# A change to a kernel

A Trainium2 kernel in raw Bass. Each change is traced through the code before it is run; then its result is given, and at the end why.

## The inputs

From the reference program:

~~~python
D_MODEL = 1024
BATCH = 1
SEQ = 256
DEPTH = 1
DEC_BATCH = 8
DEC_SEQ = 4
PAST_LEN = 1024
PAGE_SIZE = 128
CONV_CH = D_MODEL // 2
CONV_K = 3
N_HEADS = 8
N_KV_HEADS = 2
GROUP = N_HEADS // N_KV_HEADS
HEAD_DIM = 64
CMP_STRIDE = 16
CMP_LEN = 2 * CMP_STRIDE
CMP_HIDDEN = 2 * HEAD_DIM
SEL_BLOCK = 64
SEL_TOPN = 16
WINDOW = 512
BAND_BLOCK = 128
Q_BLOCK = 128
ROPE_THETA = 10000.0
PEER_HEADS = 8
PEER_NKEYS = 128
PEER_EXPERTS = PEER_NKEYS * PEER_NKEYS
PEER_QDIM = 256
PEER_HALF = PEER_QDIM // 2
PEER_TOPK = 16
PEER_BLOCK = 128
RMS_EPS = 1e-6
NEG = -1e30
FORCE_BONUS = 1e4
Q_W = N_HEADS * HEAD_DIM
KV_W = N_KV_HEADS * HEAD_DIM
IN_SIZES = (CONV_CH, CONV_CH, CONV_CH, Q_W, KV_W, KV_W, KV_W, KV_W, KV_W, KV_W, 3 * N_HEADS, 2 * D_MODEL)
IN_WIDTH = sum(IN_SIZES)
kernel_name = 'hybrid_shortconv_nsa_peer_step'
~~~

The reference program's inputs, by name, type and shape:

~~~text
x_prompt: float32 [1, 256, 1024]
x_sample: float32 [8, 4, 1024]
cache_cmp_k: float32 [1, 80, 128, 2, 64]
cache_cmp_v: float32 [1, 80, 128, 2, 64]
cache_slc_k: float32 [1, 80, 128, 2, 64]
cache_slc_v: float32 [1, 80, 128, 2, 64]
cache_win_k: float32 [1, 8, 512, 2, 64]
cache_win_v: float32 [1, 8, 512, 2, 64]
state_conv: float32 [1, 8, 2, 512]
page_table: int32 [8, 8]
norm_mix: float32 [1, 1024]
w_in: float32 [1, 1024, 4888]
conv_w: float32 [1, 3, 512]
cmp_pos_k: float32 [1, 32, 64]
cmp_w1_k: float32 [1, 32, 64, 128]
cmp_b1_k: float32 [1, 128]
cmp_w2_k: float32 [1, 128, 64]
cmp_pos_v: float32 [1, 32, 64]
cmp_w1_v: float32 [1, 32, 64, 128]
cmp_b1_v: float32 [1, 128]
cmp_w2_v: float32 [1, 128, 64]
q_norm: float32 [1, 64]
k_norm_cmp: float32 [1, 64]
k_norm_slc: float32 [1, 64]
k_norm_win: float32 [1, 64]
w_out_conv: float32 [1, 512, 1024]
w_out_nsa: float32 [1, 512, 1024]
w_o: float32 [1, 1024, 1024]
norm_ffn: float32 [1, 1024]
peer_wq: float32 [1, 1024, 2048]
peer_sub_keys: float32 [1, 8, 2, 128, 128]
peer_u: float32 [1, 16384, 1024]
peer_v: float32 [1, 16384, 1024]
~~~

## The kernel

This version passes the check below. Parts that the changes do not touch are left out, as marked.

~~~python
from contextlib import ExitStack
import numpy as np
import concourse.bass as bass
from concourse import mybir
D = 1024
SEQ = 256
NB = 8
NQ = 4
PAST = 1024
PAGE = 128
NPOOL = 80
NH, NG, R = 8, 2, 4
HD = 64
STRIDE = 16
WINDOW = 512
BLK = 64
NSEL = 17
PH, PK, PTOP = 8, 128, 16
EPS = 1e-6
NEG = -1e30
P = 128
NS = NB * NQ
NT = SEQ + NS
KC = D // P
TILES = [(0, P), (P, P), (2 * P, NS)]
QKV = 12 * HD + 4 * NG * HD + 3 * NH
PIECES = [(0, 512), (512, 512), (1024, QKV - 1024)]
PAGES = PAST // PAGE
SETB = 4
SCALE = HD ** -0.5
RING = 4
HALF = PK // 2
GT = 9
VBANK = (4, 5, 6, 7)
# ... lines 35 to 39 left out
ALU = mybir.AluOpType
ACT = mybir.ActivationFunctionType
AX = mybir.AxisListType
C_KC, C_VC, C_VS, C_NG = 768, 896, 1024, 1280
W_TOK, W_CONV, W_MG, W_YC, W_YN, W_O, W_Q, W_U, W_V, W_END = 0, 12, 24, 40, 44, 48, 56, 72, 200, 328
def columns(parts):
    at, out = 0, {}
    for name, n in parts:
        out[name] = (at, at + n)
        at += n
    return out, at
CONST, NCONST = columns([("iota", P), ("ident", P), ("ones", P), ("cos", 3 * HD), ("sin", 3 * HD), ("causal", 2 * P),
                         ("cmpmask", 32), ("newmask", 2 * NS), ("winmask", NQ), ("ov", NSEL), ("forced", NSEL),
                         ("jp1", NSEL), ("rep", 2 * P), ("gsel", NH), ("iota16", PTOP)])
SMALL, NSMALL = columns([("norm_mix", KC), ("norm_ffn", KC), ("conv_w", 12), ("b1", 2), ("pos", 32),
                         ("state", 4 * NB * 2), ("gain", 12 * HD), ("kcgain", HD), ("w2", 2 * HD)])
ARENA = PK * NT
AR, USED = columns([("a", 10752), ("b", 6984), ("qnT", 1024), ("qrT", 1024), ("qbn", 256), ("qbr", 256), ("ksT", NT),
                    ("kwT", NT), ("z", 4 * NT), ("oT", 4 * NT), ("up", 4 * 258), ("us", 4 * NB * 6), ("vnew", 768),
                    ("kcT", 4 * P + 16), ("vc", 9 * P), ("sec", 256), ("hid", 256), ("kcn", 5 * P),
                    ("vset", 6144), ("kring", 1536), ("xcp", 512), ("rr", 2 * NT)])
assert USED <= ARENA, (USED, ARENA)
UP0 = HALF * NT
RT, USED = columns([("qq", 16 * NT), ("sub", 2048), ("sp", 3 * 2048), ("lv", 256), ("li", 256), ("lf", 256),
                    ("tv", 128), ("ti", 128), ("ab", 256), ("abf", 256), ("gi", 9 * P), ("z8", 16), ("rr", 2 * NT)])
RT["cand"], RT["eq"] = (0, 2048), (2048, 4096)
assert USED <= HALF * NT, USED
STATS = NCONST + NSMALL
LISTS, HOT = P, P + 3 * NT
AUX = max(STATS + 96 + 9 * NH + 8, HOT + GT * (P + HALF))
UNITS = [(t, v) for v in range(2) for t in range(5)]
PAGED = [u for u, (t, v) in enumerate(UNITS) if t < 4]
def staged(i):
    return 2 * (i - W_Q)
def program(nc, A, O):
    with ExitStack() as ctx:
        def sb(name, shape, dt=F32):
            return ctx.enter_context(nc.sbuf_tensor(name, shape, dt))
        def sem(name):
            return ctx.enter_context(nc.semaphore(name))
        ps = ctx.enter_context(nc.psum_tensor("ps", [P, 8, 512], F32))
        aux = sb("aux", [P, AUX])
        cst, sml = aux[:, 0:NCONST], aux[:, NCONST:STATS]
        ring = sb("ring", [P, RING, 1024])
        xT = sb("xT", [P, KC, NT])
        mov_hi, mov_lo = sb("mov_hi", [P, KC, NT], F32R), sb("mov_lo", [P, KC, NT], F32R)
        w_hi, w_lo = sb("w_hi", [P, 2, 512], F32R), sb("w_lo", [P, 2, 512], F32R)
        ptab = sb("ptab", [1, 64], I32)
# ... lines 88 to 94 left out
        def C(name, n=P):
            a, b = CONST[name]
            return cst[0:n, a:b]
        def M(name):
            a, b = SMALL[name]
            return sml[:, a:b]
        def ar(name, lo=0, n=None):
            a, b = AR[name]
            return arena[:, a + lo:(b if n is None else a + lo + n)]
        def rt(name):
            a, b = RT[name]
            return arena[:, UP0 + a:UP0 + b]
        def over(x, axis, n):
            y = x.unsqueeze(axis)
            shape = list(y.shape)
            shape[axis] = n
            return y.broadcast_to(shape)
        ident = C("ident")
        rr = ar("rr").rearrange("p (i n) -> p i n", i=2)
        rr2 = rt("rr").rearrange("p (i n) -> p i n", i=2)
        h2 = arena[:, 0:KC * NT].rearrange("p (k n) -> p k n", k=KC)
        ptok = ar("b", 0, 3 * QKV).rearrange("p (t c) -> p t c", t=3)
        qn = ar("b", 3 * QKV, 768)
        qr = ar("b", 3 * QKV + 768, 768)
        tmpq = ar("b", 3 * QKV + 1536, 768)
        xsq = ar("b", 0, KC * NT).rearrange("p (k n) -> p k n", k=KC)
        xsq2 = ar("vset", 0, KC * NT).rearrange("p (k n) -> p k n", k=KC)
        mg = ar("b", 0, 16 * NT).rearrange("p (k n) -> p k n", k=16)
        mt = ar("b", 16 * NT, NT)
# ... lines 124 to 145 left out
            def __missing__(self, name):
                self[name] = sem(name)
                return self[name]
        S = Sems()
        ring_in = [sem(f"ring_in{i}") for i in range(RING)]
        def link_on(eng, s):
            count = [0]
            def link(ins):
                count[0] += 1
                ins.then_inc(s, 1)
                eng.wait_ge(s, count[0])
            return link
        flat_x = xT[:, :, :].rearrange("p k n -> p (k n)")
        kplaces = [[x[:, 512 * h:512 * h + 512] for h in range(3)] for x in (ar("kring"), ar("qnT", 0, 2048), flat_x)]
        kplaces.append([ar("qnT", 1536, 512), ar("xcp"), flat_x[:, 1536:2048]])
        def load_chunks(eng, i):
            t, v = UNITS[PAGED[i]]
            if i >= 3:
                eng.wait_ge(S["comp_mm"], PAGED[i - 3] + 1)
            for j in range(16):
                page = eng.value_load(ptab[0:1, 16 * t + j:16 * t + j + 1], min_val=0, max_val=NPOOL - 1)
                eng.dma_start(xc[:, i % 3, j, :, :, :].rearrange("p k g c -> p (k g c)"),
                              A["cache_cmp_" + "kv"[v]][bass.ds(page, 1)].rearrange("o p c -> (o p) c")).then_inc(S[f"xc_in{i % 6}"], 16)
# ... lines 169 to 178 left out
            for p in range(4):
                at = b * PAGES + 4 * h + p
                page = eng.value_load(ptab[0:1, at:at + 1], min_val=0, max_val=NPOOL - 1)
                eng.dma_start(kplaces[b % 4][h][:, p * P:(p + 1) * P], A["cache_slc_k"][bass.ds(page, 1)].rearrange("o p c -> (o p) c"))\
                    .then_inc(S[f"k_in{b % 4}_{h}"], 16)
        block = ctx.enter_context(nc.Block())
        def slot_ready(eng, i):
            eng.wait_ge(ring_in[i % RING], 16 * (i // RING + 1))
        @block.sync
        def _(sp):
            for i in range(4):
                sp.dma_start(xT[:, 2 * i:2 * i + 2, :], A["xT"][:, 2 * i:2 * i + 2, :]).then_inc(S[f"x_in{i}"], 16)
            sp.dma_start(cst[:, :], A["consts"]).then_inc(S["consts_in"], 16)
            sp.dma_start(sml[:, :], A["smalls"]).then_inc(S["smalls_in"], 16)
            def load(i):
                if i >= W_Q + RING:
                    sp.wait_ge(S["lo_ready"], 2 + staged(i - RING + 1))
                elif i >= RING:
                    sp.wait_ge(S["slots_used"], i - RING + 1)
                if i < W_CONV:
                    w = PIECES[i // 4][1]
                    sp.dma_start(ring[:, i % RING, 0:2 * w], A[f"wtok{i // 4}"][i % 4]).then_inc(ring_in[i % RING], 16)
                    return
                src = A["wT"][i - W_CONV] if i < W_YC else A["wout"][i - W_YC]
                sp.dma_start(ring[:, i % RING, :], src).then_inc(ring_in[i % RING], 16)
            for i in range(W_CONV):
                load(i)
                if i == RING - 1:
                    sp.dma_start(ar("a", 0, 4096), A["w1"]).then_inc(S["w1_in"], 16)
                    sp.wait_ge(S["ptab_in"], 16)
                    load_chunks(sp, 0)
                if i == 2 * RING - 1:
                    load_keys(sp, 0, 1)
                    load_keys(sp, 0, 2)
            for i in range(W_CONV, W_U):
                if i == W_MG:
                    load_chunks(sp, 4)
                if i == W_MG + RING:
                    load_chunks(sp, 6)
                load(i)
                if i == W_YN - 1:
                    for b in range(1, NB):
                        load_keys(sp, b, 1)
                        load_keys(sp, b, 2)
                if i == W_O - 1:
                    sp.wait_ge(S["k_scored"], 3 * NB)
                    sp.dma_start(xT[:, :, :], A["xT"]).then_inc(S["x_again"], 16)
                if i == W_Q - 1:
                    sp.dma_start(rt("sub"), A["sub"]).then_inc(S["sub_in"], 16)
            with sp.Fori(0, PK // RING) as it:
                for s in range(RING):
                    sp.wait_ge(S["lo_ready"], it * (2 * RING) + (2 + staged(W_U - RING + s + 1)))
                    sp.dma_start(ring[:, s, :], A["uT"][bass.ds(it * RING + s, 1)].rearrange("o p c -> (o p) c")).then_inc(ring_in[s], 16)
            with sp.Fori(0, PK // RING) as it:
                for s in range(RING):
                    sp.wait_ge(S["lo_ready"], it * (2 * RING) + (2 + staged(W_V - RING + s + 1)))
                    sp.dma_start(ring[:, s, :], A["v"][bass.ds(it * RING + s, 1)].rearrange("o p c -> (o p) c")).then_inc(ring_in[s], 16)
            for q in range(2):
                sp.wait_ge(S["y_ready"], 3 + q)
                sp.dma_start(O["yT"][:, 4 * q:4 * q + 4, :], xT[:, 4 * q:4 * q + 4, :]).then_inc(S["y_out"], 16)
            sp.wait_ge(S["y_out"], 32)
        @block.gpsimd
        def _(pool):
            pool.memset(ar("qbn"), 0.0).then_inc(S["u_free"], 2)
            pool.memset(ar("qbr"), 0.0).then_inc(S["hi_used"], 2)
            pool.memset(up[:, :, 0:2], 0.0).then_inc(S["w_free"], 1)
            pool.memset(hid[:, 0:128], 0.0).then_inc(S["lo_used"], 2)
            pool.memset(hid[:, 128:256], 0.0).then_inc(S["lo_ready"], 2)
            pool.memset(zero16[:, :], 0.0).then_inc(S["zeroed"], 1)
            pool.dma_start(ptab[:, :], A["pages"]).then_inc(S["ptab_in"], 16)
            pool.wait_ge(S["ptab_in"], 16)
            def load_values(s):
                for b4 in range(SETB):
                    b = SETB * s + b4
                    for p in range(PAGES):
                        page = pool.value_load(ptab[0:1, b * PAGES + p:b * PAGES + p + 1], min_val=0, max_val=NPOOL - 1)
                        pool.dma_start(vset[s][:, (b4 * 8 + p) * P:(b4 * 8 + p + 1) * P],
                                       A["cache_slc_v"][bass.ds(page, 1)].rearrange("o p c -> (o p) c")).then_inc(S[f"v_in{s}"], 16)
                    pool.dma_start(vset[s][:, 4096 + b4 * 512:4096 + (b4 + 1) * 512].rearrange("p (t c) -> p t c", t=4),
                                   A["cache_win_v"][b].rearrange("(t p) c -> p t c", p=P)).then_inc(S[f"v_in{s}"], 16)
            load_chunks(pool, 1)
            load_keys(pool, 0, 0)
            load_values(0)
            for i in (3, 5, 7):
                load_chunks(pool, i)
            for v in range(2):
                pool.dma_start(O[["wk", "wv"][v]][:, 0:WINDOW - NQ, :], A["cache_win_" + "kv"[v]][:, NQ:WINDOW, :])\
                    .then_inc(S["win_kept"], 16)
            pool.wait_ge(S["comp_mm"], 10)
            load_values(1)
            for b in range(1, NB):
                load_keys(pool, b, 0)
            pool.wait_ge(S["win_kept"], 32)
            def split_low(s, n, it=None, step=0):
                at = lambda c: c if it is None else it * step + c
                for h in range(2):
                    pool.wait_ge(S["hi_ready"], at(n + h + 1))
                    pool.wait_ge(S["lo_used"], at(n + h + 1))
                    pool.tensor_tensor(w_lo[:, h, :], ring[:, s, h * 512:(h + 1) * 512], w_hi[:, h, :].bitcast(F32), ALU.subtract)\
                        .then_inc(S["lo_ready"], 1)
            with pool.Fori(0, (W_END - W_Q) // RING) as it:
                for s in range(RING):
                    split_low(s, 2 * s, it, 2 * RING)
        @block.scalar
        def _(act):
            for i in range(4):
                act.wait_ge(S[f"x_in{i}"], 16)
                act.activation(xsq[:, 2 * i:2 * i + 2, :], xT[:, 2 * i:2 * i + 2, :], ACT.Square).then_inc(S["x_squared"], 1)
            act.wait_ge(S["x_var"], 1)
            act.activation(rr[:, 1, :], rr[:, 0, :], ACT.Sqrt).then_inc(S["x_std"], 1)
            act.wait_ge(S["ptab_in"], 16)
            load_chunks(act, 2)
            for p, (c0, w) in enumerate(PIECES):
                act.wait_ge(S["slots_used"], 4 * (p + 1))
                for t, (n0, n) in enumerate(TILES):
                    act.activation(ptok[0:n, t, c0:c0 + w], ps[0:n, 3 * (p % 2) + t, 0:w], ACT.Copy).then_inc(S["tok_copied"], 1)
            def copy_cc(c):
                act.wait_ge(S["slots_used"], W_CONV + 3 * c + 1)
                if c:
                    act.wait_ge(S["u_ready"], c)
                act.activation(rr[:, 1, :], ps[:, 5, 0:NT], ACT.Copy).then_inc(S["cc_copied"], 1)
            for t, (n0, n) in enumerate(TILES):
                act.wait_ge(S["qk_var"], t + 1)
# ... lines 302 to 346 left out
            for u, (t, v) in enumerate(UNITS):
# ... lines 348 to 356 left out
                if u:
                    act.wait_ge(S["comp_out"], u)
                L = 64 if t < 4 else 16
                view = lambda x: x[:, 0:2 * n].rearrange("p (g c) -> p g c", c=L)[:, :, 0:L - 1]
                act.activation(view(hid), view(sec), ACT.Gelu, bias=bias[:, v:v + 1]).then_inc(S["hid_ready"], 1)
                act.wait_ge(S["comp_out"], u + 1)
                if v == 0:
                    act.activation(kcn[0:n, t, :], ps[0:n, 5, 0:P], ACT.Copy).then_inc(S["cmp_copied"], 1)
                elif t < 4:
                    act.activation(vc[0:64, 2 * t:2 * t + 2, :], ps[0:64, 5, 0:256].rearrange("p (b c) -> p b c", b=2), ACT.Copy)\
                        .then_inc(S["cmp_copied"], 1)
                else:
                    act.activation(vc[0:16, 8, :], ps[0:16, 5, 0:P], ACT.Copy).then_inc(S["cmp_copied"], 1)
                if u == 6:
                    for t in range(5):
                        n = P if t < 4 else 16
                        act.wait_ge(S["kcn_turned"], t + 1)
                        act.activation(kcT[:, t * P:t * P + n], ps[:, 6 + t % 2, 0:n], ACT.Copy).then_inc(S["kcT_copied"], 1)
            for u in range(4):
                qt, g = u // 2, u % 2
                nk = P * (qt + 1)
                for c in range(4):
                    i = 4 * u + c
                    act.wait_ge(S["slots_used"], W_MG + i + 1)
                    act.activation(mg[:, i, :], ps[:, 6 + i % 2, 0:NT], ACT.Exp, scale=-1.0).then_inc(S["mg_exp"], 1)
                    if c == 0:
# ... lines 383 to 396 left out
            def sample_exps(s):
                act.wait_ge(S["sc_max"], s + 1)
                act.activation(sc[:, 1600:1663], sc[:, 1600:1663], ACT.Exp, bias=st[:, 2:3], accum_out=st[:, 10:11]).then_inc(S["sc_exp"], 1)
                act.wait_ge(S["ss_max"], s + 1)
                act.activation(sc[:, 0:1056], sc[:, 0:1056], ACT.Exp, bias=st[:, 0:1], accum_out=st[:, 8:9])
                act.activation(sc[:, 1056:1600], sc[:, 1056:1600], ACT.Exp, bias=st[:, 1:2], accum_out=st[:, 9:10]).then_inc(S["ss_exp"], 1)
            def copy_weights(s):
                act.wait_ge(S["sp_turned"], s + 1)
                act.activation(pT[:, 0:1024], ps[:, 0:2, :].rearrange("p b c -> p (b c)"), ACT.Copy).then_inc(S["spT_act"], 1)
            def copy_heads(s):
                act.wait_ge(S["so_mm"], s + 1)
                for g in range(NG):
                    for r in range(R):
                        last = act.activation(
                            oT[64 * g:64 * g + 64, r, SEQ + 16 * s:SEQ + 16 * s + 16].rearrange("p (b q) -> p b q", b=SETB),
                            ps[64 * g:64 * g + 64, 7, 0:P].rearrange("p (b g q r) -> p b g q r", b=SETB, g=NG, q=NQ)[:, :, g, :, r], ACT.Copy)
                last.then_inc(S["so_copied"], 1)
# ... lines 414 to 418 left out
            copy_heads(1)
            for k in range(KC):
                act.wait_ge(S["x1_ready"], k + 1)
                act.activation(xsq2[:, k, :], xT[:, k, :], ACT.Square).then_inc(S["x_squared"], 1)
            act.wait_ge(S["x_var"], 2)
            act.activation(rr2[:, 1, :], rr2[:, 0, :], ACT.Sqrt).then_inc(S["x_std"], 1)
            for k in range(0, KC, 2):
                act.wait_ge(S["h2_normed"], k // 2 + 1)
                act.activation(mov_hi[:, k:k + 2, :], h2[:, k:k + 2, :], ACT.Copy).then_inc(S["h2_high"], 1)
            def split_high(i, it=None):
                n = staged(i)
                at = lambda c, step: c if it is None else it * step + c
                act.wait_ge(ring_in[i % RING], at(16 * (i // RING + 1), 16))
                for h in range(2):
                    act.wait_ge(S["hi_used"], at(n + h + 1, 2 * RING))
                    act.wait_ge(S["lo_ready"], at(n + h + 1, 2 * RING))
                    act.activation(w_hi[:, h, :], ring[:, i % RING, h * 512:(h + 1) * 512], ACT.Copy).then_inc(S["hi_ready"], 1)
            def copy_query(i):
                act.wait_ge(S["lo_used"], 2 + staged(W_Q + i + 1))
                act.activation(rt("qq")[:, i * NT:(i + 1) * NT], ps[:, i % 2, 0:NT], ACT.Copy).then_inc(S["qq_copied"], 1)
# ... lines 439 to 449 left out
            def gelus(it, j0, ahead=RING):
                for s in range(RING):
                    if s < ahead:
                        split_high(W_U + j0 + s + 1, it)
                    act.wait_ge(S["lo_used"], it * (2 * RING) + (2 + staged(W_U + j0 + s + 1)))
                    act.activation(arena[:, bass.ds((it * RING + (j0 + s)) * NT, NT)], ps[:, s % 2, 0:NT], ACT.Gelu).then_inc(S["u_free"], 1)
# ... lines 456 to 468 left out
            for q in range(4):
                if q == 2:
                    act.wait_ge(S["w_free"], 1 + 64)
                with act.Fori(0, 8) as it:
                    for s in range(RING):
                        act.wait_ge(S["lo_used"], it * (2 * RING) + (2 + staged(W_V + 32 * q + s - RING + 1)))
                        act.activation(mov_hi[:, 2 * s:2 * s + 2, :].rearrange("p j n -> p (j n)"),
                                       arena[:, bass.ds((it * 8 + (HALF * (q // 2) + 2 * s)) * NT, 2 * NT)], ACT.Copy)\
                            .then_inc(S["mov_high"], 1)
                        split_high(W_V + 32 * q + s, it)
        @block.vector
        def _(dve):
            link = link_on(dve, S["dve_order"])
            def mean_square(rr):
                dve.tensor_scalar(rr[:, 0, :], ps[:, 0, 0:NT], 1.0 / D, EPS, ALU.mult, ALU.add).then_inc(S["x_var"], 1)
            def scaled(out, k, gain, rr):
                return dve.scalar_tensor_tensor(out=out[:, k, :], in0=xT[:, k, :], scalar=gain[:, k:k + 1], in1=rr[:, 0, :],
                                                op0=ALU.mult, op1=ALU.mult)
            dve.wait_ge(S["smalls_in"], 16)
            dve.wait_ge(S["consts_in"], 16)
            dve.wait_ge(S["x_sumsq"], 1)
            mean_square(rr)
            dve.wait_ge(S["x_std"], 1)
            link(dve.reciprocal(rr[:, 0, :], rr[:, 1, :]))
            for k in range(KC):
                last = scaled(xT, k, M("norm_mix"), rr)
            last.then_inc(S["h_ready"], 1)
            dve.wait_ge(S["zeroed"], 1)
            dve.tensor_copy(us[:, :, :, 0:2], M("state").rearrange("p (k b n) -> p k b n", k=4, b=NB))
            heads = lambda x: x.rearrange("p (h d) -> p h d", d=HD)
            def head_rows(t, n):
                dve.wait_ge(S["tok_copied"], 3 + t + 1)
                if t:
                    dve.wait_ge(S["qk_turned"], t)
                    dve.wait_ge(S["k_rows_out"], 32 * t)
                qk = ptok[0:n, t, 0:768]
                link(dve.tensor_tensor(tmpq[0:n, :], qk, qk, ALU.mult))
                link(dve.tensor_reduce(st[0:n, 0:12], heads(tmpq[0:n, :]), AX.X, ALU.add))
                dve.tensor_scalar(st[0:n, 0:12], st[0:n, 0:12], 1.0 / HD, EPS, ALU.mult, ALU.add).then_inc(S["qk_var"], 1)
# ... lines 508 to 518 left out
            def conv(c):
                dve.wait_ge(S["cc_copied"], c + 1)
                dve.wait_ge(S["slots_used"], W_CONV + 3 * c + 2)
                dve.tensor_tensor(up[:, c, 2:258], ps[:, 6, 0:SEQ], rr[:, 1, 0:SEQ], ALU.mult)
                dve.tensor_tensor(us[:, c, :, 2:6], ps[:, 6, SEQ:NT].rearrange("p (b n) -> p b n", b=NB),
                                  rr[:, 1, SEQ:NT].rearrange("p (b n) -> p b n", b=NB), ALU.mult).then_inc(S["u_ready"], 1)
                dve.wait_ge(S["u_ready"], c + 1)
                z_p, z_s = zT[:, c, 0:SEQ], zT[:, c, SEQ:NT].rearrange("p (b n) -> p b n", b=NB)
# ... lines 527 to 546 left out
            for u, (t, v) in enumerate(UNITS):
# ... lines 548 to 550 left out
                L = 64 if t < 4 else 16
# ... lines 552 to 570 left out
            for u in range(4):
# ... lines 572 to 580 left out
                link(dve.tensor_scalar(st[:, 8:12], st[:, 8:12], NEG / 10, None, ALU.max))
                dve.tensor_tensor(cs, cs, over(st[:, 8:12], 2, 16), ALU.subtract).then_inc(S["pc_shift"], 1)
                s8 = sc[:, 0:8 * nk].rearrange("p (i c) -> p i c", c=nk)
                scores = ps[:, 0:2 * (qt + 1), :].rearrange("p b c -> p (b c)").rearrange("p (i c) -> p i c", c=nk)
# ... lines 585 to 614 left out
            def y_product(slot, m):
                if m % 2:
                    dve.wait_ge(S["slots_used"], slot + m // 2 + 1)
                else:
                    dve.wait_ge(S["y_even"], (4 if slot == W_YN else 0) + m // 2 + 1)
            def gate_conv(chunks):
                for m in chunks:
                    y_product(W_YC, m)
                    dve.tensor_tensor(mg[:, m, :], ps[:, 4 + m % 2, 0:NT], mg[:, m, :], ALU.mult).then_inc(S["yc_used"], 1)
# ... lines 624 to 669 left out
            gate_conv((6, 7))
            for m in range(KC):
                y_product(W_YN, m)
                if m:
                    dve.wait_ge(S["merged"], m)
                link(dve.tensor_tensor(mt, ps[:, 4 + m % 2, 0:NT], mg[:, 8 + m, :], ALU.mult))
                dve.tensor_tensor(mg[:, m, :], mg[:, m, :], mt, ALU.add).then_inc(S["merged"], 1)
            dve.wait_ge(S["x_again"], 16)
            for m in range(KC):
                dve.wait_ge(S["slots_used"], W_O + m + 1)
                dve.tensor_tensor(xT[:, m, :], xT[:, m, :], ps[:, 2 + m % 2, 0:NT], ALU.add).then_inc(S["x1_ready"], 1)
            dve.wait_ge(S["x_sumsq"], 2)
            mean_square(rr2)
            dve.wait_ge(S["x_std"], 2)
            link(dve.reciprocal(rr2[:, 0, :], rr2[:, 1, :]))
            for k in range(KC):
                last = scaled(h2, k, M("norm_ffn"), rr2)
                if k % 2:
                    last.then_inc(S["h2_normed"], 1)
            for k in range(0, KC, 2):
                two = slice(k, k + 2)
                dve.wait_ge(S["h2_high"], k // 2 + 1)
                dve.tensor_tensor(mov_lo[:, two, :], h2[:, two, :], mov_hi[:, two, :].bitcast(F32), ALU.subtract).then_inc(S["h2_split"], 1)
            for t, (n0, n) in enumerate(TILES):
                sp, cand, eq = (rt(x)[0:n, :] for x in ("sp", "cand", "eq"))
                sp = sp[:, t * 2048:(t + 1) * 2048]
                lv, li, lf, tv, ti, ab, abf, z8 = (rt(x)[0:n, :] for x in ("lv", "li", "lf", "tv", "ti", "ab", "abf", "z8"))
                gi = rt("gi")[0:n, 3 * P * t:3 * P * (t + 1)]
                def top16(groups, width, src, val, idx):
                    for half in range(2):
                        for i in range(groups):
                            last = dve.max(out=val[:, 16 * i + 8 * half:16 * i + 8 * half + 8], in_=src[:, i * width:(i + 1) * width])
                        link(last)
                        for i in range(groups):
                            last = dve.max_index(out=idx[:, 16 * i + 8 * half:16 * i + 8 * half + 8],
# ... lines 705 to 719 left out
                link(dve.tensor_copy(z8[:, 0:8], t3[:, :, 0]))
                dve.tensor_tensor(t3, t3, over(z8[:, 0:8], 2, PTOP), ALU.subtract).then_inc(S["top_shift"], 1)
                u = ti.bitcast(U32)
                dve.tensor_scalar(ab[:, 0:P].bitcast(U32), u, 4, None, ALU.logical_shift_right)
# ... lines 724 to 742 left out
            def one_hots(it, g, half, g0):
                for x in range(GT):
                    n = it * (2 * GT) + ((g0 + g) * GT + x)
                    dve.tensor_scalar(oh[:, x, 0:P], C("iota"), i1T[:, bass.ds(n, 1)], None, ALU.is_equal)
                    last = dve.tensor_scalar(oh[:, x, P:P + HALF], C("iota")[:, HALF * half:HALF * half + HALF],
                                             i2T[:, bass.ds(n, 1)], gT[:, bass.ds(n, 1)], ALU.is_equal, ALU.mult)
                last.then_inc(S["oh_ready"], 1)
            def weigh(it, g, half, g0):
                dve.wait_ge(S["route_mm"], it * 2 + (32 * half + g0 + g + 1))
                w = arena[:, HALF * half * NT:HALF * (half + 1) * NT].rearrange("p (j n) -> p n j", n=NT)[:, bass.ds(it * (2 * GT) + (g0 + g) * GT, GT), :]
                dve.tensor_tensor(w, ps[:, 2:4, :].rearrange("p b c -> p (b c)")[:, 0:GT * HALF].rearrange("p (n j) -> p n j", n=GT),
                                  w, ALU.mult).then_inc(S["w_free"], 1)
            def split_moving(it, q, s):
                dve.wait_ge(S["mov_high"], it * RING + (32 * q + s + 1))
                dve.tensor_tensor(mov_lo[:, 2 * s:2 * s + 2, :].rearrange("p j n -> p (j n)"),
                                  arena[:, bass.ds((it * 8 + (HALF * (q // 2) + 2 * s)) * NT, 2 * NT)],
                                  mov_hi[:, 2 * s:2 * s + 2, :].rearrange("p j n -> p (j n)").bitcast(F32), ALU.subtract)\
                    .then_inc(S["mov_ready"], 1)
            dve.wait_ge(S["u_free"], 2 + HALF)
# ... lines 762 to 766 left out
            for q in range(4):
# ... lines 768 to 777 left out
                for m in range(4):
                    x = xT[:, 4 * (q % 2) + m, :]
                    last = dve.tensor_tensor(x, x, ps[:, VBANK[m], 0:NT], ALU.add)
                last.then_inc(S["y_ready"], 1)
        @block.tensor
        def _(pe):
            def project(i, bank, rhs, n=KC, at=0):
                slot_ready(pe, i)
                for k in range(n):
                    last = pe.matmul(ps[:, bank, 0:NT], ring[:, i % RING, at + k * P:at + (k + 1) * P], rhs[:, k, :],
                                     start=(k == 0), stop=(k == n - 1))
                return last
            def square_sum(x, k):
                return pe.matmul(ps[:, 0, 0:NT], C("ones"), x[:, k, :], start=(k == 0), stop=(k == KC - 1))
            pe.wait_ge(S["consts_in"], 16)
            for k in range(KC):
                pe.wait_ge(S["x_squared"], k // 2 + 1)
                last = square_sum(xsq, k)
            last.then_inc(S["x_sumsq"], 1)
            pe.wait_ge(S["h_ready"], 1)
            for p, (c0, w) in enumerate(PIECES):
                if p == 2:
                    pe.wait_ge(S["tok_copied"], 3)
                for i in range(4):
                    slot_ready(pe, 4 * p + i)
                    for kk in range(2):
                        k = 2 * i + kk
                        for t, (n0, n) in enumerate(TILES):
                            last = pe.matmul(ps[0:n, 3 * (p % 2) + t, 0:w], xT[:, k, n0:n0 + n],
                                             ring[:, (4 * p + i) % RING, kk * w:(kk + 1) * w], start=(k == 0), stop=(k == KC - 1))
                    last.then_inc(S["slots_used"], 1)
            def conv_chunks(c):
                if c == 0:
                    pe.wait_ge(S["tok_copied"], 6)
                else:
                    pe.wait_ge(S["cc_copied"], c)
                project(W_CONV + 3 * c, 5, xT).then_inc(S["slots_used"], 1)
                if c:
                    pe.wait_ge(S["u_ready"], c)
                project(W_CONV + 3 * c + 1, 6, xT).then_inc(S["slots_used"], 1)
                if c:
                    pe.wait_ge(S["z_ready"], c)
                project(W_CONV + 3 * c + 2, 7, xT).then_inc(S["slots_used"], 1)
            def comp_in(u):
                t, v = UNITS[u]
                if u == 0:
                    pe.wait_ge(S["w1_in"], 16)
                if t < 4:
                    i = PAGED.index(u)
                    pe.wait_ge(S[f"xc_in{i % 6}"], 256 * (i // 6 + 1))
                if u >= 2:
                    pe.wait_ge(S["hid_sum"], u - 1)
                for half in range(2):
                    for k in range(8):
                        if t < 4:
                            src = xc[:, i % 3, :, k, :, :].rearrange("p j g c -> p g j c")
                            dst = ps[:, 3 + u % 2, 256 * half:256 * half + 256].rearrange("p (g j c) -> p g j c", g=NG, j=16)
                        else:
                            src, dst = xcp[:, v, k, :, :], ps[:, 3 + u % 2, 256 * half:256 * half + 32].rearrange("p (g c) -> p g c", g=NG)
                        last = pe.matmul(dst, w1[:, v, 8 * half + k, :], src, start=(k == 0), stop=(k == 7))
                last.then_inc(S["comp_mm"], 1)
# ... lines 839 to 861 left out
            pe.wait_ge(S["qT_copied"], 3)
            def comp_out(u):
                t, v = UNITS[u]
                n = P if t < 4 else 16
                pe.wait_ge(S["hid_ready"], u + 1)
                if u:
                    pe.wait_ge(S["cmp_copied"], u)
                w2 = M("w2")[:, v * HD:(v + 1) * HD]
                if v == 0 or t == 4:
                    for g in range(NG):
                        last = pe.matmul(ps[0:n, 5, g * HD:(g + 1) * HD], hid[:, g * n:(g + 1) * n], w2, start=True, stop=True)
                else:
                    for b in range(2):
                        for g in range(NG):
                            last = pe.matmul(ps[0:64, 5, b * P + g * HD:b * P + (g + 1) * HD], hid[:, g * P + b * 64:g * P + b * 64 + 64], w2,
                                             start=True, stop=True)
                last.then_inc(S["comp_out"], 1)
            for u in range(2, 10):
                comp_in(u)
                comp_out(u - 2)
                if u == 9:
                    comp_out(8)
                    comp_out(9)
                if u == 8:
                    for t in range(5):
                        n = P if t < 4 else 16
                        pe.wait_ge(S["kcn_ready"], 1 if t < 4 else 2)
                        if t >= 2:
                            pe.wait_ge(S["kcT_copied"], t - 1)
                        pe.transpose(ps[:, 6 + t % 2, 0:n], kcn[0:n, t, :], ident[0:n, 0:n]).then_inc(S["kcn_turned"], 1)
            pe.wait_ge(S["kcT_copied"], 5)
            pe.wait_ge(S["cmp_copied"], 10)
            pe.wait_ge(S["vnew_ready"], 3)
            for u in range(4):
                qt, g = u // 2, u % 2
                nk = P * (qt + 1)
                lane, n0 = slice(64 * g, 64 * g + 64), qt * P
                if u:
                    pe.wait_ge(S["pT_act"], u)
# ... lines 901 to 908 left out
                for i in range(4 * u, 4 * u + 4):
                    if i >= 2:
                        pe.wait_ge(S["mg_exp"], i - 1)
                    project(W_MG + i, 6 + i % 2, xT).then_inc(S["slots_used"], 1)
                pe.wait_ge(S["p_weights"], u + 1)
                for i in range(8):
# ... lines 915 to 938 left out
            def score(s):
# ... lines 940 to 942 left out
                for b4 in range(SETB):
                    b = SETB * s + b4
                    rows = slice(32 * b4, 32 * b4 + 32)
                    pe.matmul(ps[rows, 3, 0:NS], qbr[:, b, :], ksT[:, SEQ:NT], start=True, stop=True)
                    pe.matmul(ps[rows, 3, NS:2 * NS], qbr[:, b, :], kwT[:, SEQ:NT], start=True, stop=True)
# ... lines 948 to 951 left out
            def turn_compressed(s):
                pe.wait_ge(S["cn_ready"], s + 1)
                pe.transpose(ps[0:63, 3, 128:256], sc[:, 1600:1663], ident).then_inc(S["cn_turned"], 1)
            def block_scores(s):
                pe.wait_ge(S["p4_ready"], s + 1)
                pe.matmul(ps[:, 3, 256:256 + NSEL], pT[0:63, 2080:2208], C("ov")[0:63, :], start=True, stop=True).then_inc(S["blk_mm"], 1)
            def conv_out(chunks):
                for m in chunks:
                    if m >= 2:
                        pe.wait_ge(S["yc_used"], m - 1)
                    last = project(W_YC + m // 2, 4 + m % 2, zT, 4, (m % 2) * 512)
                    last.then_inc(S["slots_used" if m % 2 else "y_even"], 1)
            def turn_weights(s):
                pe.wait_ge(S["s_weights"], s + 1)
                for i in range(12):
                    c0 = i * P if i < 8 else 1056 + (i - 8) * P
                    pe.transpose(ps[:, i // 4, (i % 4) * P:(i % 4 + 1) * P], sc[:, c0:c0 + P], ident)
                pe.transpose(ps[0:32, 3, 0:P], sc[:, 1024:1056], ident)
                pe.transpose(ps[0:32, 3, P:2 * P], sc[:, 1568:1600], ident)
                pe.transpose(ps[0:63, 3, 2 * P:3 * P], sc[:, 1664:1727], ident).then_inc(S["sp_turned"], 1)
# ... lines 972 to 1009 left out
            pe.wait_ge(S["so_copied"], 2)
            pe.wait_ge(S["yc_used"], KC)
            for m in range(KC):
                if m >= 2:
                    pe.wait_ge(S["merged"], m - 1)
                last = project(W_YN + m // 2, 4 + m % 2, oT, 4, (m % 2) * 512)
                last.then_inc(S["slots_used" if m % 2 else "y_even"], 1)
            pe.wait_ge(S["merged"], KC)
            for m in range(KC):
                if m >= 2:
                    pe.wait_ge(S["x1_ready"], m - 1)
                project(W_O + m, 2 + m % 2, mg).then_inc(S["slots_used"], 1)
                if m >= 2:
                    pe.wait_ge(S["x_squared"], 4 + m - 1)
                    square_sum(xsq2, m - 2)
            for k in range(KC - 2, KC):
                pe.wait_ge(S["x_squared"], 4 + k + 1)
                last = square_sum(xsq2, k)
            last.then_inc(S["x_sumsq"], 1)
            def split_project(n, bank, it=None):
                at = lambda c: c if it is None else it * (2 * RING) + c
                for h in range(2):
                    pe.wait_ge(S["hi_ready"], at(n + h + 1))
                    for mov in (mov_hi, mov_lo):
                        for k in range(4):
                            last = pe.matmul(ps[:, bank, 0:NT], w_hi[:, h, k * P:(k + 1) * P], mov[:, 4 * h + k, :],
                                             start=(h == 0 and k == 0 and mov is mov_hi), stop=False, skip_group_check=True)
                    last.then_inc(S["hi_used"], 1)
                    pe.wait_ge(S["lo_ready"], at(2 + n + h + 1))
                    for k in range(4):
                        last = pe.matmul(ps[:, bank, 0:NT], w_lo[:, h, k * P:(k + 1) * P], mov_hi[:, 4 * h + k, :],
                                         start=False, stop=(h == 1 and k == 3), skip_group_check=True)
                    last.then_inc(S["lo_used"], 1)
            pe.wait_ge(S["h2_split"], 4)
            for i in range(16):
                if i >= 2:
# ... lines 1046 to 1056 left out
            def expert_tile(it, j0, s):
                pe.wait_ge(S["u_free"], it * RING + (j0 + s + 1))
                split_project(staged(W_U + j0 + s), s % 2, it)
            def routing(it, half, g):
                pe.wait_ge(S["oh_ready"], it * 2 + (32 * half + g + 1))
                pe.wait_ge(S["w_free"], it * 2 + (32 * half + g + 1))
                for x in range(GT):
                    at = x * HALF
                    last = pe.matmul(ps[:, 2 + at // 512, at % 512:at % 512 + HALF], oh[:, x, 0:P], oh[:, x, P:P + HALF], start=True, stop=True)
                last.then_inc(S["route_mm"], 1)
# ... lines 1067 to 1081 left out
            for q in range(4):
# ... lines 1083 to 1086 left out
                with pe.Fori(0, 8) as it:
                    for s in range(RING):
                        n = staged(W_V + 32 * q + s)
                        pe.wait_ge(S["mov_ready"], it * RING + (32 * q + s + 1))
                        for h in range(2):
                            pe.wait_ge(S["hi_ready"], it * (2 * RING) + (n + h + 1))
                            for m in range(4):
                                for mov in (mov_hi, mov_lo):
                                    last = pe.matmul(ps[:, VBANK[m], 0:NT], w_hi[:, h, m * P:(m + 1) * P], mov[:, 2 * s + h, :],
                                                     start=False, stop=False, skip_group_check=True)
                            last.then_inc(S["hi_used"], 1)
                            pe.wait_ge(S["lo_ready"], it * (2 * RING) + (2 + n + h + 1))
                            for m in range(4):
                                last = pe.matmul(ps[:, VBANK[m], 0:NT], w_lo[:, h, m * P:(m + 1) * P], mov_hi[:, 2 * s + h, :],
                                                 start=False, stop=False, skip_group_check=True)
                            last.then_inc(S["lo_used"], 1)
                        if q < 2 and s % 2 == 0:
                            routing(it, 1, 16 * q + s // 2)
def constants():
    f = np.float32
    c = np.zeros((P, NCONST), f)
    def put(name, x):
        a, b = CONST[name]
        c[:x.shape[0], a:b] = x
    pos = np.concatenate([np.arange(SEQ), np.tile(PAST + np.arange(NQ), NB)]).astype(f)
# ... lines 1112 to 1119 left out
    put("iota", np.tile(np.arange(P, dtype=f), (P, 1)))
# ... lines 1121 to 1140 left out
    put("forced", np.tile(forced, (P, 1)))
    put("jp1", np.tile(np.arange(1, NSEL + 1, dtype=f), (P, 1)))
# ... lines 1143 to 1147 left out
    put("iota16", np.tile(np.arange(PTOP, dtype=f), (P, 1)))
    return c
def kernel(x_prompt, x_sample, cache_cmp_k, cache_cmp_v, cache_slc_k, cache_slc_v, cache_win_k, cache_win_v, state_conv,
           page_table, norm_mix, w_in, conv_w, cmp_pos_k, cmp_w1_k, cmp_b1_k, cmp_w2_k, cmp_pos_v, cmp_w1_v, cmp_b1_v,
           cmp_w2_v, q_norm, k_norm_cmp, k_norm_slc, k_norm_win, w_out_conv, w_out_nsa, w_o, norm_ffn, peer_wq,
           peer_sub_keys, peer_u, peer_v):
    import concourse.bacc as _bacc
# ... lines 1155 to 1162 left out
    def chunks(m):
        k, n = m.shape
        return m.reshape(k // P, P, n // P, P).transpose(2, 1, 0, 3).reshape(n // P, P, k // P * P)
    feed = {"xT": x.T.reshape(KC, P, NT).transpose(1, 0, 2), "consts": constants()}
    for p, (c0, n) in enumerate(PIECES):
        feed[f"wtok{p}"] = tok[:, c0:c0 + n].reshape(4, 2, P, n).transpose(0, 2, 1, 3).reshape(4, P, 2 * n)
# ... lines 1169 to 1177 left out
    gain = np.concatenate([np.tile(a(q_norm)[0], 8), np.tile(a(k_norm_slc)[0], 2), np.tile(a(k_norm_win)[0], 2)])
    feed["smalls"] = np.concatenate([
        a(norm_mix)[0].reshape(KC, P).T, a(norm_ffn)[0].reshape(KC, P).T,
        a(conv_w)[0].reshape(3, 4, P).transpose(2, 0, 1).reshape(P, 12), np.stack([a(cmp_b1_k)[0], a(cmp_b1_v)[0]], 1),
        pos.reshape(2, 16, 2 * HD).transpose(2, 0, 1).reshape(P, 32), state, np.tile(gain, (P, 1)),
        np.tile(a(k_norm_cmp)[0], (P, 1)), a(cmp_w2_k)[0], a(cmp_w2_v)[0]], 1)
    assert feed["smalls"].shape == (P, NSMALL)
    pt = a(page_table)
    feed["pages"] = pt.reshape(1, 64)
# ... lines 1187 to 1193 left out
    feed["sub"] = a(peer_sub_keys)[0].reshape(16, P, P).transpose(2, 0, 1).reshape(P, 2048)
    feed["uT"] = a(peer_u)[0].reshape(PK, PK, KC, P).transpose(1, 3, 2, 0).reshape(PK, P, D)
    feed["v"] = a(peer_v)[0].reshape(PK, 2, 32, 2, 2, 512).transpose(1, 4, 2, 0, 3, 5).reshape(PK, P, 1024)
    nc = _bacc.Bacc("TRN2", target_bir_lowering=False, num_devices=1)
    arrays, A, O = {}, {}, {}
    for name, v in feed.items():
        v = np.ascontiguousarray(v)
        arrays["in_" + name] = v
        A[name] = nc.dram_tensor("in_" + name, v.shape, mybir.dt.from_np(v.dtype), kind="ExternalInput").ap()
    shapes = {"yT": (P, KC, NT), "kc": (NT, P), "vc": (NT, P), "ks": (NT, P), "vs": (NT, P), "kw": (SEQ, P), "vw": (SEQ, P),
              "wk": (NB, WINDOW, P), "wv": (NB, WINDOW, P), "cstate": (P, 4 * 18)}
    for name, shape in shapes.items():
        O[name] = nc.dram_tensor("out_" + name, shape, F32, kind="ExternalOutput").ap()
# ... lines 1207 to 1219 left out
~~~

## The check

Each version is built for the chip and then run in the instruction-level simulator with its race detector on. The run must end, and the outputs must be finite and agree with the reference within bounds. A version can fail by a data race, a semaphore race, a deadlock, NaN or inf, wrong values, a read of memory that it has not written, or a refusal by the build. The simulator fills memory that was never written with NaN and refuses most reads of bytes that still belong to an earlier tile. The race detector takes semaphore waits and drains, with what follows from them, as order. Queue order serves between TensorE's matmuls and transposes, except in the row-tile case below; on another engine it does not order a compute instruction's write after an earlier compute instruction's read, whatever the distance. It also counts as data races, when nothing orders them, two engines on one PSUM bank and 32-partition quadrant, reads included; two matmuls from different row tiles of one tiling mode into one bank and quadrant; and two Pool instructions in which different Q7 cores both read or both write the same 16 partitions, the cores being counted from each operand's start partition. A wait on an engine's compute instruction covers its earlier compute instructions. Most reads of SBUF or PSUM bytes last written under another tensor's name are refused, padding included.

## Change 1, to the kernel above

~~~diff
--- before.py
+++ after.py
@@ -188,8 +188,6 @@
         def _(sp):
             for i in range(4):
                 sp.dma_start(xT[:, 2 * i:2 * i + 2, :], A["xT"][:, 2 * i:2 * i + 2, :]).then_inc(S[f"x_in{i}"], 16)
-            sp.dma_start(cst[:, :], A["consts"]).then_inc(S["consts_in"], 16)
-            sp.dma_start(sml[:, :], A["smalls"]).then_inc(S["smalls_in"], 16)
             def load(i):
                 if i >= W_Q + RING:
                     sp.wait_ge(S["lo_ready"], 2 + staged(i - RING + 1))
@@ -281,6 +279,8 @@
                     split_low(s, 2 * s, it, 2 * RING)
         @block.scalar
         def _(act):
+            act.dma_start(cst[:, :], A["consts"]).then_inc(S["consts_in"], 16)
+            act.dma_start(sml[:, :], A["smalls"]).then_inc(S["smalls_in"], 16)
             for i in range(4):
                 act.wait_ge(S[f"x_in{i}"], 16)
                 act.activation(xsq[:, 2 * i:2 * i + 2, :], xT[:, 2 * i:2 * i + 2, :], ACT.Square).then_inc(S["x_squared"], 1)
@@ -367,7 +367,7 @@
                         .then_inc(S["cmp_copied"], 1)
                 else:
                     act.activation(vc[0:16, 8, :], ps[0:16, 5, 0:P], ACT.Copy).then_inc(S["cmp_copied"], 1)
-                if u == 6:
+                if u == 7:
                     for t in range(5):
                         n = P if t < 4 else 16
                         act.wait_ge(S["kcn_turned"], t + 1)
@@ -491,8 +491,7 @@
             dve.wait_ge(S["x_std"], 1)
             link(dve.reciprocal(rr[:, 0, :], rr[:, 1, :]))
             for k in range(KC):
-                last = scaled(xT, k, M("norm_mix"), rr)
-            last.then_inc(S["h_ready"], 1)
+                scaled(xT, k, M("norm_mix"), rr).then_inc(S["h_ready"], 1)
             dve.wait_ge(S["zeroed"], 1)
             dve.tensor_copy(us[:, :, :, 0:2], M("state").rearrange("p (k b n) -> p k b n", k=4, b=NB))
             heads = lambda x: x.rearrange("p (h d) -> p h d", d=HD)
@@ -682,14 +681,16 @@
             mean_square(rr2)
             dve.wait_ge(S["x_std"], 2)
             link(dve.reciprocal(rr2[:, 0, :], rr2[:, 1, :]))
-            for k in range(KC):
-                last = scaled(h2, k, M("norm_ffn"), rr2)
-                if k % 2:
-                    last.then_inc(S["h2_normed"], 1)
+            def low_tokens(k):
+                dve.wait_ge(S["h2_high"], k // 2 + 1)
+                dve.tensor_tensor(mov_lo[:, k:k + 2, :], h2[:, k:k + 2, :], mov_hi[:, k:k + 2, :].bitcast(F32), ALU.subtract)\
+                    .then_inc(S["h2_split"], 1)
             for k in range(0, KC, 2):
-                two = slice(k, k + 2)
-                dve.wait_ge(S["h2_high"], k // 2 + 1)
-                dve.tensor_tensor(mov_lo[:, two, :], h2[:, two, :], mov_hi[:, two, :].bitcast(F32), ALU.subtract).then_inc(S["h2_split"], 1)
+                scaled(h2, k, M("norm_ffn"), rr2)
+                scaled(h2, k + 1, M("norm_ffn"), rr2).then_inc(S["h2_normed"], 1)
+                if k >= 2:
+                    low_tokens(k - 2)
+            low_tokens(KC - 2)
             for t, (n0, n) in enumerate(TILES):
                 sp, cand, eq = (rt(x)[0:n, :] for x in ("sp", "cand", "eq"))
                 sp = sp[:, t * 2048:(t + 1) * 2048]
@@ -794,7 +795,6 @@
                 pe.wait_ge(S["x_squared"], k // 2 + 1)
                 last = square_sum(xsq, k)
             last.then_inc(S["x_sumsq"], 1)
-            pe.wait_ge(S["h_ready"], 1)
             for p, (c0, w) in enumerate(PIECES):
                 if p == 2:
                     pe.wait_ge(S["tok_copied"], 3)
@@ -802,6 +802,8 @@
                     slot_ready(pe, 4 * p + i)
                     for kk in range(2):
                         k = 2 * i + kk
+                        if p == 0:
+                            pe.wait_ge(S["h_ready"], k + 1)
                         for t, (n0, n) in enumerate(TILES):
                             last = pe.matmul(ps[0:n, 3 * (p % 2) + t, 0:w], xT[:, k, n0:n0 + n],
                                              ring[:, (4 * p + i) % RING, kk * w:(kk + 1) * w], start=(k == 0), stop=(k == KC - 1))
@@ -878,9 +880,10 @@
                 last.then_inc(S["comp_out"], 1)
             for u in range(2, 10):
                 comp_in(u)
-                comp_out(u - 2)
+                if u == 2:
+                    comp_out(0)
+                comp_out(u - 1)
                 if u == 9:
-                    comp_out(8)
                     comp_out(9)
                 if u == 8:
                     for t in range(5):
~~~

### Trace

1. The hunks in diff order.
- Hunk 1 (SP): the loads of `cst` (`consts_in`) and `sml` (`smalls_in`) leave the SP queue.
- Hunk 2 (ACT): the same two loads head the ACT queue, with the same destinations, sources and counts of 16.
- Hunk 3 (ACT): the five `kcT` evacuations from banks 6 and 7 move from `u == 6` to `u == 7`.
- Hunk 4 (DVE): `h_ready` rises by 1 for each of 8 `scaled` instructions, not once after all.
- Hunk 5 (DVE): the `mov_lo` subtractions interleave with the `h2` scaling. Semaphores are `h2_normed`, `h2_high`, `h2_split`.
- Hunks 6 and 7 (PE): one wait for `h_ready` 1 becomes `h_ready` k+1 inside piece 0 (banks 0 to 2).
- Hunk 8 (PE): `comp_out` trails `comp_in` by one unit instead of two (bank 5, `hid`).

2. Constant loads. Is a DMA from this engine legal? Both loads are F32 to F32 from DRAM into SBUF, with neither cast nor accumulate. The Trainium skill's DMA page puts plain transfers on SP or ACT. ACT already issues `load_chunks(act, 2)`, so no third hardware-DGE engine is added. The columns 0:NCONST and NCONST:STATS are disjoint. Each semaphore gets one DMA, and 16 is its full count.

3. Who reads these bytes first? PE uses `C("ones")` after `pe.wait_ge(S["consts_in"], 16)`. DVE reads `M("norm_mix")` after `dve.wait_ge(S["smalls_in"], 16)`. PE reads `M("w2")` in `comp_out` after `hid_ready`, which comes from ACT's Gelu on DVE's `sec`, so it descends from DVE's `smalls_in` wait. Does any printed reader lean on SP queue position? None does, and ACT's issue of the loads has no wait before it that could close a cycle.

4. `h_ready`, by hand. DVE writes `xT[:,0]`, giving 1, then `xT[:,1]`, giving 2, up to 8 at k=7. PE piece 0: i=0 has k=0 and k=1, waiting for 1 and 2. A middle trip, i=2, waits for 5 and 6. The last, i=3, waits for 7 and 8. Each matmul reads only `xT[:, k, n0:n0+n]`, which is the chunk counted. Pieces 1 and 2 have no wait, but PE already passed 8. Later `project(..., xT)` calls follow it too.

5. Does the earlier start collide in PSUM bank 0? DVE's `mean_square` reads `ps[:, 0, 0:NT]` and the first matmul with start overwrites bank 0. `x_var` leads to ACT's Sqrt, `x_std`, the reciprocal and then `scaled` k=0, whose increment is `h_ready` 1. The bank read is therefore complete before the first token matmul. The remaining `scaled` instructions touch only `xT`, `sml` and `rr`, so DVE is in no PSUM bank during piece 0.

6. Does `scaled` overwrite `xT` under another reader? ACT's Square instructions read `xT`. PE waits for `x_squared` up to 4 before `x_sumsq`, and DVE waits for `x_sumsq` 1. The count of `h_ready` is waited on only by PE in the printed lines. A wait for 1 meant as "all done" in an omitted part would now be weak; none is visible, and it is not guessed at.

7. `h2` stage by hand.
- k=0: scale 0 and 1, `h2_normed` 1, no subtraction.
- k=2: scale 2 and 3, `h2_normed` 2, then `low_tokens(0)` waits for `h2_high` 1.
- k=6: scale 6 and 7, `h2_normed` 4, then `low_tokens(4)` waits for 3.
- Tail: `low_tokens(6)` waits for 4.

ACT at k needs `h2_normed` k//2+1, always issued by DVE before the matching wait. No cycle exists.

8. Is `low_tokens`' read of `h2` ordered after its writes on the same engine? The Trainium skill warns that the DVE DRAIN does not protect such a read. Here the chain is `scaled(k+1)` incrementing `h2_normed`, ACT waiting on it, `h2_high`, then DVE's wait. A wait on k+1 covers chunk k. `mov_hi[:, k:k+2]` is written by the very ACT instruction counted.

9. Does the interleave create a write after an earlier read? `low_tokens(k-2)` writes `mov_lo` chunks k-2 and k-1. The next `scaled` writes `h2` chunks k+2 and k+3, while the subtraction read k-2 and k-1. The areas are disjoint. `rr2` is only read there. All operands start at partition 0. PE still waits for `h2_split` 4, reached after the last subtraction, and earlier users of the `h2` area lie behind `x_sumsq` 2 as before.

10. `comp_out` order on PE.
- u=2: `comp_in(2)`, `comp_out(0)`, `comp_out(1)`.
- u=3: `comp_in(3)`, `comp_out(2)`.
- u=8: `comp_in(8)`, `comp_out(7)`, transposes.
- u=9: `comp_in(9)`, `comp_out(8)`, `comp_out(9)`.

Every unit from 0 to 9 appears once and in order, so counts `comp_out` 1 to 10 keep their meaning.

11. Can PE block in `comp_out(1)` at u=2? It needs `hid_ready` 2 and `cmp_copied` 1. ACT unit 1's Gelu waits for `comp_out` 1, already issued, and for DVE's sum of unit 1, whose matmuls are done in `comp_in(1)`. `cmp_copied` 1 follows `comp_out(0)`. A middle trip, u=5: `comp_out(4)` needs `hid_ready` 5, with `comp_in(4)` issued in the trip before. Then `comp_in(6)` waits for `hid_sum` 5, already produced. Loads wait only on `comp_mm`, whose producers still come in order.

12. The critical trip, u=8. `comp_out(7)` waits for `hid_ready` 8, ACT's Gelu of unit 7. If ACT still stopped in unit 6 for `kcn_turned`, neither would move. Hunk 3 moves that stop: ACT finishes unit 6, does Gelu 7, waits for `comp_out` 8, copies, then waits for `kcn_turned` 1 to 5. PE issues `comp_out(7)` before the transposes, so ACT reaches them. Transposes t=2 to 4 wait for `kcT_copied` 1 to 3, each supplied by ACT there. `comp_in(9)` needs `hid_sum` 8 and `comp_out(8)` needs `hid_ready` 9, which ACT gives after its five copies. The cycle suspected is absent.

13. Do the `kcn` rows exist by then? Key units are 0 to 4, with `cmp_copied` 5 after `comp_out(4)`, now at u=5, earlier than before. `kcn_ready` is raised in DVE lines left out. A wait there on `kcn_turned` before unit 7's sum would stall; nothing printed suggests it.

14. Banks and buffers. `hid` for unit u is rewritten after `act.wait_ge(S["comp_out"], u)`. Bank 5 is rewritten after `cmp_copied` u. Banks 6 and 7 take transposes later than before, and `pe.wait_ge(S["kcT_copied"], 5)` still stands before the scores and the `W_MG` projections. `cmp_copied` 8 no longer implies the `kcT` copies, but PE waits for those by name.

15. Weighing. No fault has been found in any hunk. The riskiest new access is the wait on unit 7 before the transposes, closed by `if u == 7:` on ACT. The riskiest early read is `xT[:, k]`, closed by `pe.wait_ge(S["h_ready"], k + 1)`. What remains is the omitted DVE unit code and an unseen `h_ready` waiter. The forecast is a pass.

Verdict before the run: it passes the check (chance of passing: 89 in 100).

### Result

The version passed the check.

## Why change 1 passed

A near version deadlocked:

~~~text
DeadlockException: Deadlock detected!
simulate(): machine quiescent with 11 timeline(s) still parked — deadlock:
  Core 0: PE waits for ACT, ACT waits for PE.
  The program has branches, so an instruction said to be still to come may never run.
  Core 0: PE is stuck at I-8397 (EventSemaphore, just before kernel.py:878): hid_ready (Sem167) is 7 and must be >= 8. ACT I-4189 (Activation, kernel.py:361) would add 1, but comes 8 instructions after I-4175, where ACT is stuck; 2 more instructions would add to it.
[cut]
~~~

From that version to this one:

~~~diff
--- before.py
+++ after.py
@@ -368,5 +368,5 @@
                 else:
                     act.activation(vc[0:16, 8, :], ps[0:16, 5, 0:P], ACT.Copy).then_inc(S["cmp_copied"], 1)
-                if u == 6:
+                if u == 7:
                     for t in range(5):
                         n = P if t < 4 else 16
~~~

The easiest place to break was `if u == 8:` on PE. There `comp_out(u - 1)` is `comp_out(7)`, issued before the transposes, and it waits for `hid_ready` 8, which ACT's Gelu of unit 7 raises. ACT's evacuation loop must therefore come after that Gelu. `if u == 7:` puts it there: ACT raises `hid_ready` 8, waits for `comp_out` 8, copies, then waits for `kcn_turned` 1 to 5, which PE can now reach.

The near version differs only in `if u == 6:`. Its message says that `hid_ready` is 7 and must be >= 8 and that ACT I-4189 would add 1 but comes 8 instructions after I-4175, where ACT is stuck. The message does not name ACT's wait; it is likely a wait for `kcn_turned` in that loop, which PE feeds only after `comp_out(7)`. "2 more instructions would add to it" fits units 8 and 9.

In the kernel before the change, `comp_out(u - 2)` at `u == 8` was `comp_out(6)`, needing only `hid_ready` 7, so a stop in ACT's unit 6 was harmless.

The deciding rule comes from the code and the message: each queue issues its instructions in order, so a wait blocks those behind it. The simulator pass settles nothing about the chip.

The trace in hindsight. The forecast was right. Step 12 decided it: it described the stop in unit 6 that the near version hits and closed it with hunk 3. Recounted: `comp_out(7)` needs `hid_ready` 8; `comp_in(9)` needs `hid_sum` 8; transposes t=2 to 4 need `kcT_copied` 1 to 3; `low_tokens(4)` needs `h2_high` 3. Steps 6 and 13 left doubts on omitted lines: another waiter on `h_ready`, and DVE's handling around `kcn_ready`. The pass shows that neither makes this version fail the check.

To carry over. When a software pipeline on one engine is shortened by a unit, recount what each blocking wait on the partner engine now precedes, especially side work tied to one loop index, and confirm that the partner issues the newly needed increment before it stops for that work.
